# A change to a kernel

A Trainium2 kernel in raw Bass. Each change is traced through the code before it is run; then its result is given, and at the end why.

## The inputs

From the reference program:

~~~python
D_MODEL = 4096
BATCH = 1
SEQ = 256
DEPTH = 1
N_MIXERS = 2
N_ATTN_LAYERS = (DEPTH + N_MIXERS - 1) // N_MIXERS
N_POOL_LAYERS = DEPTH // N_MIXERS
HEAD_DIM = 128
N_HEADS = D_MODEL // HEAD_DIM
N_KV = 8
GROUP = N_HEADS // N_KV
Q_W = N_HEADS * HEAD_DIM
KV_W = N_KV * HEAD_DIM
ATTN_IN_W = 2 * Q_W + 2 * KV_W
WINDOW = 128
BLOCK = 128
ATTN_SCALE = HEAD_DIM ** -0.5
POOL_EXPAND = 2
POOL_W = POOL_EXPAND * D_MODEL
POOL_WINDOWS = (2, 4, 8, 16)
N_POOL_GROUPS = len(POOL_WINDOWS)
POOL_GW = POOL_W // N_POOL_GROUPS
PLE_DIM = 256
EPS = 1e-6
kernel_name = "hybrid_swa_pool_ple_encoder"
_drawn_inputs = setup_inputs
def setup_inputs(seed: int = 0) -> dict:
    key = jax.random.key(seed)
    ks = jax.random.split(key, 16)
    f32 = jnp.float32
    nrm = lambda k, shape, s: jax.random.normal(k, shape, f32) * s
    return {
        "x": nrm(ks[0], (BATCH, SEQ, D_MODEL), 1.0),
        "p": nrm(ks[1], (DEPTH, BATCH, SEQ, PLE_DIM), 1.0),
        "norm_g": 1.0 + nrm(ks[2], (DEPTH, D_MODEL), 0.02),
        "attn_w_in": nrm(ks[3], (N_ATTN_LAYERS, D_MODEL, ATTN_IN_W), D_MODEL ** -0.5),
        "attn_q_norm_g": 1.0 + nrm(ks[4], (N_ATTN_LAYERS, HEAD_DIM), 0.02),
        "attn_k_norm_g": 1.0 + nrm(ks[5], (N_ATTN_LAYERS, HEAD_DIM), 0.02),
        "attn_sink": nrm(ks[6], (N_ATTN_LAYERS, N_HEADS), 0.5),
        "attn_w_out": nrm(ks[7], (N_ATTN_LAYERS, Q_W, D_MODEL), Q_W ** -0.5),
        "pool_w_in": nrm(ks[8], (N_POOL_LAYERS, D_MODEL, 2 * POOL_W), D_MODEL ** -0.5),
        "pool_w_grp": nrm(ks[9], (N_POOL_LAYERS, N_POOL_GROUPS, POOL_GW, POOL_GW), POOL_GW ** -0.5),
        "pool_scale": 1.0 + nrm(ks[10], (N_POOL_LAYERS, POOL_W), 0.1),
        "pool_w_out": nrm(ks[11], (N_POOL_LAYERS, POOL_W, D_MODEL), POOL_W ** -0.5),
        "ple_norm_g": 1.0 + nrm(ks[12], (DEPTH, D_MODEL), 0.02),
        "ple_w_gate": nrm(ks[13], (DEPTH, D_MODEL, D_MODEL), D_MODEL ** -0.5),
        "ple_w_proj": nrm(ks[14], (DEPTH, PLE_DIM, D_MODEL), PLE_DIM ** -0.5),
    }
def setup_inputs(seed=0):
    import zlib
    import numpy as np
    out = dict(_drawn_inputs(seed))
    spreads = {}
    factors = {'norm_g': 8.0,
     'attn_q_norm_g': 8.0,
     'attn_k_norm_g': 8.0,
     'attn_sink': 5.96,
     'ple_norm_g': 64.0,
     'p': 3.717,
     'ple_w_gate': 5.554,
     'ple_w_proj': 3.706}
    for name, (base, spread) in spreads.items():
        noise = np.random.default_rng([zlib.crc32(name.encode()), seed]).standard_normal(out[name].shape)
        drawn = base * np.exp(spread * noise) if base else spread * noise
        out[name] = __import__('jax').numpy.asarray(drawn.astype(out[name].dtype))
    for name, factor in factors.items():
        out[name] = (out[name] * factor).astype(out[name].dtype)
    return out
~~~

## The kernel

This version passes the check below. Parts that the changes do not touch are left out, as marked.

~~~python
import concourse.bass as bass
from concourse import mybir
from contextlib import ExitStack
from dataclasses import dataclass
F32 = mybir.dt.float32
F32R = mybir.dt.float32r
I32 = mybir.dt.int32
ALU = mybir.AluOpType
ACT = mybir.ActivationFunctionType
X_AXIS = mybir.AxisListType.X
P = 128
SEQ = 256
D_MODEL = 4096
TOK = SEQ // P
KT = D_MODEL // P
N = 512
HEAD_DIM = 128
N_KV = 8
GROUP = 4
KV_W = N_KV * HEAD_DIM
Q_W = D_MODEL
PLE = 256
PLE_T = PLE // P
# ... lines 24 to 28 left out
RING = 4
AHEAD = RING
G_Q0 = 4
G_Z = lambda c: 5 + 2 * c
G_OUT = G_Z(N_KV - 1) + 1
NOUT = D_MODEL // N
PAIRS = NOUT // 2
# ... lines 36 to 38 left out
N_EXT = QUADS // 2 - 1
X_CHUNKS, Z_CHUNKS, Y_CHUNKS = (4, 6), (6, 8), (1, 4)
OUT_OPS, GATE_OPS = 12, 8
P1, P6, P5, P7 = 4, 5, 6, 7
# ... lines 43 to 56 stand in the diff
    pair: int
    pos: int
# ... lines 59 to 124 left out
        q.raw = min((0, 2, RING), key=lambda r: raw_free[r + 1])
# ... lines 126 to 131 left out
def encoder_layer(nc, x, xT, pT, norm_gT, w_in, q_gT, k_gT, sink, w_out, ple_gT, w_gate, w_proj, out):
    x = x[0]
    w_in, w_out, w_gate, w_proj, out = w_in[0], w_out[0], w_gate[0], w_proj[0], out[0]
    ctx = ExitStack()
    with ctx:
        def sb(name, shape, dt=F32):
            return ctx.enter_context(nc.sbuf_tensor(name, shape, dt))
        def sem(name):
            return ctx.enter_context(nc.semaphore(name))
        aT_hi = sb("aT_hi", [P, KT, SEQ], F32R)
        aT_lo = sb("aT_lo", [P, KT, SEQ], F32R)
        with ExitStack() as under:
            stage = under.enter_context(nc.sbuf_tensor("stage", [P, KT * SEQ], F32))
        sb("stage_low", [P, 4096])
        wp_hi, wp_lo = (sb(name, [P, PLE_T, N], F32R)[:, :, :] for name in ("wp_hi", "wp_lo"))
        ext_stage = sb("ext_stage", [P, 2, 1024], F32R)
        stage4 = stage[:, :].rearrange("q (c h n) -> q c h n", c=8, h=2)
        nextT = stage[:, :].rearrange("q (j t) -> q j t", t=SEQ)
        nextT4 = stage[:, :].rearrange("q (c a t) -> q c a t", a=4, t=SEQ)
        raw = sb("raw", [P, RING, 2 * N])
        w_hi = sb("w_hi", [P, RING, 2 * N], F32R)
        w_lo = sb("w_lo", [P, RING, 2 * N], F32R)
# ... lines 154 to 156 left out
        PT_hi, PT_lo = sb("PT_hi", [P, TOK, GROUP * P], F32R), sb("PT_lo", [P, TOK, GROUP * P], F32R)
# ... lines 158 to 169 left out
        ext_hi, ext_lo = sb("ext_hi", [P, N_EXT, 3, P], F32R), sb("ext_lo", [P, N_EXT, 3, P], F32R)
        sb("arena_mid", [P, 3328])
        ext_arena = sb("ext_arena", [P, 2, 1024], F32R)
# ... lines 173 to 177 left out
        S = at(5632, 1024).rearrange("q (h s) -> q h s", h=GROUP)
# ... lines 179 to 189 left out
        wp0_raw = [cc[:, b, :].rearrange("q (a n) -> q a n", a=PLE_T) for b in range(2)]
        u = at(9472, 512)
# ... lines 192 to 204 stand in the diff
            return copy_at.get(g, copy_at[G_Q0])
        def tile(t, b):
            return cc[:, t, b * N:(b + 1) * N]
        def pj(t, b):
            return stage4[:, 2 * t + b, 0, :]
        def x1r(m, t, b):
            return T[:, b, :] if (m, t) == (PAIRS - 1, 1) else stage4[:, b, 1, :]
# ... lines 212 to 228 left out
        bank = [ctx.enter_context(nc.psum_tensor(f"bank{i}", [P, N], F32)) for i in range(8)]
        acc = [bank[0:2], bank[2:4]]
        raw_in = [sem(f"raw_in{i}") for i in range(RING)]
# ... lines 232 to 238 stand in the diff
        ident_zero, ident_ready = sem("ident_zero"), sem("ident_ready")
        iota_ready, dist_f, dist_neg = sem("iota_ready"), sem("dist_f"), sem("dist_neg")
# ... lines 241 to 248 left out
        kv_hi, kv_lo = sem("kv_hi"), sem("kv_lo")
# ... lines 250 to 261 left out
        wp_in = [sem(f"wp_in{b}") for b in range(2)]
        wp_top, wp_split, proj_ps, pj_out = sem("wp_top"), sem("wp_split"), sem("proj_ps"), sem("pj_out")
# ... lines 264 to 270 stand in the diff
        raw_in += [sem(f"raw_in{k}") for k in (4, 5)]
        def pair_quads(s, m):
# ... lines 273 to 279 left out
        def _(sp):
            def load(h, i, w, col):
                if not (isinstance(h, int) and h < RING):
                    sp.wait_ge(lo_done, h - (RING - 1))
                src = w[2 * P * i:2 * P * (i + 1), bass.ds(col, N)].rearrange("(a q) n -> q a n", q=P)
                dst = raw[:, i % RING, :].rearrange("q (a n) -> q a n", a=2)
                sp.dma_start(dst, src).then_inc(raw_in[i % RING], 16)
# ... lines 287 to 289 left out
            def load_x(j, n, landed):
                src = xT[P * j:P * (j + n), :].rearrange("(j q) t -> q j t", q=P)
                sp.dma_start(nextT[:, j:j + n, :], src).then_inc(landed, 16)
            def load_keys(j):
                if j >= RING:
                    sp.wait_ge(lo_done, j - (RING - 1))
                sp.dma_start(raw[:, j % RING, :], w_in[P * j:P * (j + 1), Q_W:Q_W + KV_W]).then_inc(raw_in[j % RING], 16)
# ... lines 297 to 302 stand in the diff
            load_keys(2)
            sp.wait_ge(raw_in[1], 16)
            for j in range(3, KT):
                load_keys(j)
                if j in X_AFTER:
                    k = X_AFTER.index(j) + 1
# ... lines 309 to 316 left out
            def load_quad(q):
                w = w_out if q.stage == OUT else w_gate
                if q.pair == 0 and q.raw == RING:
                    sp.wait_ge(conv_lo, QUADS * (q.stage + 1))
                for h in range(2):
                    sp.wait_ge(lo_done, q.raw_free[h])
# ... lines 323 to 326 left out
                    else:
                        col = (2 * q.pair + b) * N
                        src = w[j * P:(j + 2) * P, col:col + N].rearrange("(a q) n -> q a n", q=P)
                        dst = dst.rearrange("q (a n) -> q a n", a=2)
                    sp.dma_start(dst, src).then_inc(raw_in[q.raw + h], 16)
# ... lines 332 to 345 left out
            def load_x1r(m, t):
# ... lines 347 to 352 left out
                else:
                    sp.wait_ge(out_ready, 4 * m + 2 * t)
                src = out[t * P:(t + 1) * P, m * 2 * N:(m + 1) * 2 * N].rearrange("q (b n) -> q b n", b=2)
                dst = T[:, 0:2, :] if (m, t) == (PAIRS - 1, 1) else stage4[:, 0:2, 1, :]
                sp.dma_start(dst, src).then_inc(x1r_in, 16)
            def store(m):
                sp.wait_ge(out_ready, 4 * m + 4)
                sp.dma_start(out[:, m * 2 * N:(m + 1) * 2 * N].rearrange("(t q) n -> q t n", q=P), cc).then_inc(out_stored, 16)
            for k, q in enumerate(loads):
# ... lines 362 to 369 left out
                elif n == 4 and s == GATE and m == 0:
                    sp.wait_ge(spilled, 16 * PAIRS)
                    sp.wait_ge(x1_tp, NOUT)
                    sp.wait_ge(x1_sq, 4 * PAIRS)
# ... lines 374 to 379 left out
                elif n == 13 and s == GATE:
                    load_x1r(m, 0)
                    if m < PAIRS - 1:
                        sp.wait_ge(wp_split, 2 * m + 2)
                        for b in range(2):
# ... lines 385 to 394 stand in the diff
            pool.wait_ge(ident_zero, 1)
# ... lines 396 to 427 left out
        def _(act):
            def hi_half(g, i):
                act.wait_ge(raw_in[i % RING], g * (16 * HALVES // RING) + 16 * (i // RING + 1))
                if not (isinstance(g, int) and g == 0 and i < RING):
                    act.wait_ge(pe_half, g * HALVES + (i - RING + 1))
                nc.scalar.activation(w_hi[:, i % RING, :], raw[:, i % RING, :], ACT.Copy).then_inc(hi_done, 1)
            def hi_seven(g, i, n):
                act.wait_ge(raw_in[i % RING], g * (16 * HALVES // RING) + 16 * (i // RING + 1))
                act.wait_ge(pe_half, g * HALVES + (i - RING + 1))
                nc.scalar.activation(w_hi[:, i % RING, B256:], raw[:, i % RING, B256:], ACT.Copy).then_inc(hi_done, 1)
                act.wait_ge(sum_step, n * 3 + 3)
                nc.scalar.activation(slot_hi[SEVEN_SLOT[i]], T7.rearrange("q k n -> q (k n)"), ACT.Copy)\
                  .then_inc(sum_hi, 1)
            def scaled_x(i):
                act.wait_ge(xT_lo, HALVES)
                for j in (2 * i, 2 * i + 1):
# ... lines 444 to 452 stand in the diff
            def scale_sums(g, n):
# ... lines 454 to 456 left out
                nc.scalar.activation(both[:, 0, B256:], copy7(g)[:, 0:B256], ACT.Copy, scale=r[:, 0:1])
                nc.scalar.activation(both[:, 0, 0:B256], both[:, 0, 0:B256], ACT.Copy, scale=r[:, 0:1])
# ... lines 459 to 465 stand in the diff
                act.wait_ge(x_landed[i // 2], 16)
                for jj in range(2):
                    j = 2 * i + jj
                    last = nc.scalar.activation(aT_hi[:, j, :], nextT[:, j, :], ACT.Copy, scale=g1T[:, j:j + 1])
                last.then_inc(xT_hi, 1)
            def x_squares(m):
# ... lines 472 to 474 left out
                nc.scalar.activation(xT_sq[m % 2], nextT[:, 8 * m:8 * m + 8, :], ACT.Square).then_inc(sq_ready, 1)
# ... lines 476 to 527 left out
            def ext_hi_part(s, chunks, count):
                lo, hi = chunks
# ... lines 530 to 539 left out
            def s1_hi(s):
                q = pair_quads(s, 0)[7]
                act.wait_ge(pe_half, ends(q, 1))
                lo, hi = Y_CHUNKS
# ... lines 544 to 590 left out
            def gate_sigmoids(m):
                for (t, b), op in (((0, 0), 1), ((0, 1), 4), ((1, 0), 7), ((1, 1), 8)):
                    act.wait_ge(evac, evac_base(GATE, m) + op)
                    nc.scalar.activation(tile(t, b), tile(t, b), ACT.Sigmoid, scale=r[:, t:t + 1]).then_inc(gate_ready, 1)
            def wp_hi_part(m, b):
                act.wait_ge(wp_in[b], 16 * m + 16)
                if m == 0:
                    q = pair_quads(OUT, PAIRS - 1)[QUADS - 1]
                    act.wait_ge(pe_half, ends(q, 1))
                    nc.scalar.activation(wp0_hi[b], wp0_raw[b], ACT.Copy).then_inc(wp_top, 1)
                else:
                    act.wait_ge(proj_ps, 2 * m + b)
                    act.wait_ge(conv_lo, 2 * QUADS)
                    nc.scalar.activation(wp_hi, wp_raw[b], ACT.Copy).then_inc(wp_top, 1)
            def pj_copy(m, b):
                act.wait_ge(proj_ps, 2 * m + b + 1)
                act.wait_ge(gated, 4 * m)
# ... lines 608 to 613 left out
            def first_tiles():
                act.wait_ge(x_first, 16)
                nc.scalar.activation(aT_hi[:, 0, :], nextT[:, 0, :], ACT.Copy, scale=g1T[:, 0:1]).then_inc(first_xhi, 1)
                act.wait_ge(w_first, 16)
                nc.scalar.activation(w_hi[:, 0, 0:N], raw[:, 0, 0:N], ACT.Copy).then_inc(first_hi, 1)
                act.wait_ge(raw_in[0], 16)
# ... lines 620 to 626 stand in the diff
                for j in (2 * i, 2 * i + 1):
                    hi_half(j // HALVES, j % HALVES)
# ... lines 629 to 636 left out
            for g in (2, 3, 4):
                for i in range(HALVES):
                    if g >= G_V1 and i in seven_steps(g):
                        hi_seven(g, i, seven_nth(g, i))
                    else:
                        hi_half(g, i)
                    if i == 8 and g <= 3:
                        k_transposed(g - 2)
                    elif i == 7 and g == 4:
# ... lines 646 to 655 stand in the diff
                        copy_products(g, g * HALVES + seven_steps(g)[-1] + 1)
            def attention(c, i):
                if i == 0:
                    scale_sums(G_Q0, c + 1)
# ... lines 660 to 673 left out
                elif i == 2:
                    z_sigmoid(c)
# ... lines 676 to 688 stand in the diff
                    if i == 5:
                        halve_bias(c)
                    elif i == 9:
# ... lines 692 to 697 stand in the diff
                attention(c, i)
                if i >= AHEAD:
                    if i < AHEAD + 8:
                        convert_hi(i - AHEAD, G_Z(c), go_T, (i - AHEAD) // 2 + 1)
# ... lines 702 to 741 left out
            for s in (OUT, GATE):
                for m in range(PAIRS):
                    for q in pair_quads(s, m):
                        pos = q.pos
                        for h in range(q.units):
# ... lines 747 to 795 left out
                            if s == GATE and (pos, h) == (14, 1):
                                if m < PAIRS - 1:
                                    wp_hi_part(m + 1, 0)
# ... lines 799 to 807 stand in the diff
                dve.wait_ge(hi_done, g * HALVES + (i + 1))
                nc.vector.tensor_tensor(w_lo[:, i % RING, :], raw[:, i % RING, :],
                                        w_hi[:, i % RING, :].bitcast(F32), ALU.subtract).then_inc(lo_done, 1)
            def sums_seven(g, i, n):
                dve.wait_ge(raw_in[i % RING], g * (16 * HALVES // RING) + 16 * (i // RING + 1))
                if not (isinstance(n, int) and n == 0):
                    dve.wait_ge(sum_lo, n)
                b = raw[:, i % RING, :].rearrange("q (k n) -> q k n", k=4)
                nc.vector.tensor_tensor(T7[:, 1:3, :], b[:, 1:3, :], b[:, 0:1, :].to_broadcast([P, 2, B256]), ALU.subtract)\
                  .then_inc(sum_step, 1)
                dve.wait_ge(sum_step, n * 3 + 1)
                nc.vector.tensor_tensor(T7[:, 0, :], b[:, 2, :], T7[:, 1, :], ALU.add).then_inc(sum_step, 1)
                dve.wait_ge(sum_step, n * 3 + 2)
                nc.vector.tensor_tensor(T7[:, 3, :], b[:, 3, :], T7[:, 0, :], ALU.subtract).then_inc(sum_step, 1)
            def lo_seven(g, i, n):
                dve.wait_ge(hi_done, g * HALVES + (i + 1))
                nc.vector.tensor_tensor(w_lo[:, i % RING, B256:], raw[:, i % RING, B256:],
                                        w_hi[:, i % RING, B256:].bitcast(F32), ALU.subtract).then_inc(lo_done, 1)
                dve.wait_ge(sum_hi, n + 1)
                nc.vector.tensor_tensor(slot_lo[SEVEN_SLOT[i]], T7.rearrange("q k n -> q (k n)"),
                                        slot_hi[SEVEN_SLOT[i]].bitcast(F32), ALU.subtract).then_inc(sum_lo, 1)
            def comb_x(i, n):
                dve.wait_ge(x_scaled, n + 1)
                a11, a21 = nextT[:, 2 * i, 0:P], nextT[:, 2 * i, P:2 * P]
                a12, a22 = nextT[:, 2 * i + 1, 0:P], nextT[:, 2 * i + 1, P:2 * P]
                nc.vector.scalar_tensor_tensor(a22, a21, -1.0, a22, ALU.mult, ALU.subtract).then_inc(comb_own, 1)
                dve.wait_ge(comb_own, 3 * n + 1)
                nc.vector.tensor_tensor(a21, a11, a21, ALU.subtract).then_inc(comb_own, 1)
                dve.wait_ge(comb_own, 3 * n + 2)
                nc.vector.scalar_tensor_tensor(a11, a22, -1.0, a11, ALU.mult, ALU.subtract).then_inc(comb_own, 1)
                dve.wait_ge(comb_own, 3 * n + 3)
# ... lines 839 to 847 stand in the diff
                dve.wait_ge(sum_lo, sevens)
                nc.vector.tensor_tensor(both[:, 1, 0:B256], bank[7][:, 0:B256], p1, ALU.add).then_inc(p_sums, 1)
                dve.wait_ge(p_sums, n * 4 + 1)
                nc.vector.tensor_tensor(both[:, 1, B256:], bank[7][:, B256:], both[:, 1, 0:B256], ALU.add).then_inc(p_sums, 1)
                nc.vector.tensor_tensor(both[:, 0, 0:B256], both[:, 1, 0:B256], p5, ALU.add).then_inc(p_sums, 1)
                dve.wait_ge(p_sums, n * 4 + 3)
                nc.vector.tensor_tensor(both[:, 1, 0:B256], both[:, 1, B256:], p5, ALU.add).then_inc(p_sums, 1)
            nc.vector.memset(kc_hi[:, :].bitcast(F32), 0.0).then_inc(warm_ready, 1)
# ... lines 856 to 858 left out
            nc.vector.scalar_tensor_tensor(dist, dist, -1.0, dist, ALU.mult, ALU.min).then_inc(dist_neg, 1)
# ... lines 860 to 875 left out
            nc.vector.tensor_tensor(w_lo[:, 0, 0:N], raw[:, 0, 0:N], w_hi[:, 0, 0:N].bitcast(F32), ALU.subtract)\
              .then_inc(first_lo, 1)
            dve.wait_ge(hi_done, 1)
            nc.vector.tensor_tensor(w_lo[:, 0, N:2 * N], raw[:, 0, N:2 * N], w_hi[:, 0, N:2 * N].bitcast(F32),
# ... lines 880 to 886 stand in the diff
                    last = x_low(j)
                last.then_inc(xT_lo, 1)
                for j in (2 * i, 2 * i + 1):
                    lo_half(j // HALVES, j % HALVES)
                if i in SQUARE_STEPS:
                    add_squares(SQUARE_STEPS.index(i))
# ... lines 893 to 910 left out
            def qk_squares(g):
                dve.wait_ge(acc_free, g + 1)
                flat = qk.rearrange("q t n -> q (t n)")
                nc.vector.tensor_tensor(squares, flat, flat, ALU.mult).then_inc(qk_sq, 1)
# ... lines 915 to 930 left out
            nc.vector.tensor_scalar(nsink[:, :], nsink[:, :], -1.0, None, ALU.mult).then_inc(nsink_ready, 1)
            for g in (2, 3, 4):
                e = g - 2
                for i in range(HALVES):
# ... lines 935 to 952 left out
                    elif i == 6 and g <= 3:
                        dve.wait_ge(qk_rstd, e + 1)
                        nc.vector.tensor_tensor(
                            qk.rearrange("q t (h n) -> q (t h) n", n=HEAD_DIM),
                            qk.rearrange("q t (h n) -> q (t h) n", n=HEAD_DIM),
                            rstd[:, :, :].rearrange("q t h -> q (t h)").unsqueeze(2)
# ... lines 959 to 972 stand in the diff
                    last = nc.vector.scalar_tensor_tensor(qT_lo[:, t, :], bank[4 + t][:, :], qgT[:, :],
                                                          qT_hi[:, t, :].bitcast(F32), ALU.mult, ALU.subtract)
# ... lines 975 to 987 left out
            def maxima(c, b):
# ... lines 989 to 995 left out
                nc.vector.tensor_tensor(sd[:, b, :], nm[:, b, :], sinks, ALU.subtract).then_inc(max_ready, 1)
# ... lines 997 to 1035 left out
            def gating(c, i):
# ... lines 1037 to 1044 left out
                elif i == 6:
                    dve.wait_ge(sz_tp, c + 1)
                    dve.wait_ge(o_ready, c * 2 + 2)
                    for jj in range(2):
                        heads = oT.rearrange("q b (h n) -> q h b n", h=GROUP)[:, 2 * jj:2 * jj + 2]
                        last = nc.vector.tensor_tensor(
                            nextT[:, bass.ds(c * 4 + 2 * jj, 2), :].rearrange("q h (b n) -> q h b n", b=TOK),
                            bank[4 + jj][:, :].rearrange("q (h b n) -> q h b n", h=2, b=TOK), heads, ALU.mult)
                    last.then_inc(go_T, 1)
            def convert_lo(k, i):
# ... lines 1055 to 1076 stand in the diff
                attention(c, i)
                if i >= AHEAD:
                    if i < AHEAD + 8:
                        convert_lo(i - AHEAD + 1, i - AHEAD)
            def lo_unit(q, h):
                dve.wait_ge(hi_done, ends(q, h))
                dst, top = slot_lo[q.slots[h]], slot_hi[q.slots[h]].bitcast(F32)
                if q.strassen and h == 0:
                    dst, top, src = dst[:, 0:N], top[:, 0:N], raw_set(q.raw)[:, 0, 0:N]
# ... lines 1086 to 1089 left out
                nc.vector.tensor_tensor(dst, src, top, ALU.subtract).then_inc(lo_done, 1)
            def weight_sums_1(q):
                for h in range(2):
                    dve.wait_ge(raw_in[q.raw + h], q.raw_count)
                dve.wait_ge(lo_done, q.sums_free)
                if q.pair == 0 and q.i == strassen_from(q.stage, 0):
                    dve.wait_ge(ext_done, 3 * q.stage + 3)
                elif q.stage == GATE and q.i == strassen_from(GATE, q.pair):
                    dve.wait_ge(evac, evac_base(GATE, q.pair - 1) + GATE_OPS)
                both = raw_set(q.raw)
                nc.vector.tensor_tensor(T[:, 1:3, :], both[:, :, N:2 * N],
                                        both[:, 0, :].rearrange("q (b n) -> q b n", b=2), ALU.subtract).then_inc(t_done, 1)
            def weight_sums_2(q):
                b21, b22 = raw_set(q.raw)[:, 1, 0:N], raw_set(q.raw)[:, 1, N:2 * N]
                dve.wait_ge(t_done, 3 * q.nth + 1)
                nc.vector.tensor_tensor(T[:, 0, :], b22, T[:, 1, :], ALU.subtract).then_inc(t_done, 1)
                dve.wait_ge(t_done, 3 * q.nth + 2)
                nc.vector.tensor_tensor(T[:, 3, :], b21, T[:, 0, :], ALU.subtract).then_inc(t_done, 1)
            def combos(s, chunks, count):
                lo, hi = chunks
                base = 9 * s + 3 * (count - 1)
                part = combos_of[chunks].rearrange("q (e k t) -> q e k t", k=3, t=P)
# ... lines 1112 to 1124 left out
            def ext_lo_part(s, chunks, count):
                lo, hi = chunks
# ... lines 1127 to 1132 left out
            def s1_lo(s):
                lo, hi = Y_CHUNKS
# ... lines 1135 to 1239 left out
            def gate_products(m):
                dve.wait_ge(pj_out, 2 * m + 2)
                for k, (t, b) in enumerate(TILES):
                    dve.wait_ge(gate_ready, 4 * m + k + 1)
                    nc.vector.tensor_tensor(tile(t, b), pj(t, b), tile(t, b), ALU.mult).then_inc(gated, 1)
            def outputs(m, t):
                dve.wait_ge(x1r_in, 16 * (2 * m + t + 1))
                for b in range(2):
                    dve.wait_ge(gated, 4 * m + 2 * t + b + 1)
                    nc.vector.tensor_tensor(tile(t, b), x1r(m, t, b), tile(t, b), ALU.add).then_inc(out_ready, 1)
            def wp_lo_part(m, b):
                dve.wait_ge(wp_top, 2 * m + b + 1)
                if m == 0:
                    dst, src, top = wp0_lo[b], wp0_raw[b], wp0_hi[b]
                else:
                    dst, src, top = wp_lo, wp_raw[b], wp_hi
                nc.vector.tensor_tensor(dst, src, top.bitcast(F32), ALU.subtract).then_inc(wp_split, 1)
            def row_means():
                dve.wait_ge(x1_sq, 4 * PAIRS)
                nc.vector.tensor_reduce(ssr[:, :], ss1[:, :, :], X_AXIS, ALU.add).then_inc(ss_sum, 1)
# ... lines 1260 to 1266 stand in the diff
                x11, x12, x21, x22 = tile(0, 0), tile(0, 1), tile(1, 0), tile(1, 1)
                dve.wait_ge(p1_out, PAIRS + 1)
# ... lines 1269 to 1271 left out
                add_bank(x12, P5, x22, ALU.add)
                add_bank(x21, P7, x22, ALU.add)
# ... lines 1274 to 1296 stand in the diff
                    for q in qs:
                        pos = q.pos
# ... lines 1299 to 1342 left out
            last_sum_of(0)
            last_sum_of(1)
            last_product(0)
            last_output(0)
            last_product(1)
# ... lines 1348 to 1357 stand in the diff
                for jj in range(2):
                    whi = w_hi[:, i % RING, jj * N:(jj + 1) * N]
                    wlo = w_lo[:, i % RING, jj * N:(jj + 1) * N]
                    for t in range(TOK):
                        ahi, alo = hi_of(jj, t), lo_of(jj, t)
                        nc.tensor.matmul(outs[t][:, :], ahi, wlo, start=first and jj == 0, stop=False)
                        nc.tensor.matmul(outs[t][:, :], ahi, whi, start=False, stop=False)
                        last = nc.tensor.matmul(outs[t][:, :], alo, whi, start=False, stop=final and jj == 1)
                last.then_inc(pe_half, 1)
            def a_tile(j, t):
                return aT_hi[:, j, t * P:(t + 1) * P], aT_lo[:, j, t * P:(t + 1) * P]
            def half(g, i, pair):
# ... lines 1370 to 1376 stand in the diff
                shi, slo = slot_hi[SEVEN_SLOT[i]], slot_lo[SEVEN_SLOT[i]]
# ... lines 1378 to 1387 stand in the diff
                    if products7 is summed:
                        pe.wait_ge(sum_lo, n + 1)
                    for ps, (ahi, alo), hi, lo, k, begins, closes in products7:
                        cols = slice(k * B256, (k + 1) * B256)
                        nc.tensor.matmul(ps, ahi, lo[:, cols], start=begins, stop=False)
                        nc.tensor.matmul(ps, ahi, hi[:, cols], start=False, stop=False)
                        last = nc.tensor.matmul(ps, alo, hi[:, cols], start=False, stop=closes)
                last.then_inc(pe_half, 1)
# ... lines 1396 to 1406 left out
                last.then_inc(done, 1)
# ... lines 1408 to 1418 stand in the diff
                        nc.tensor.matmul(ps, ahi, wlo[:, cols], start=j == 0, stop=False)
                        nc.tensor.matmul(ps, ahi, whi[:, cols], start=False, stop=False)
                        last = nc.tensor.matmul(ps, alo, whi[:, cols], start=False, stop=j == KT - 1)
                last.then_inc(pe_half, 1)
            pe.wait_ge(warm_ready, 1)
# ... lines 1424 to 1434 left out
            for g in (2, 3, 4):
# ... lines 1436 to 1439 left out
                for i in range(HALVES):
                    if g >= G_V1 and i in seven_steps(g):
# ... lines 1442 to 1448 stand in the diff
                    else:
# ... lines 1450 to 1455 left out
            def scores(c, b):
                if b == 0:
                    pe.wait_ge(kv_lo, c + 1)
# ... lines 1459 to 1485 left out
            def attention(c, i):
                if i == 1:
                    pe.wait_ge(acc_free, c * 2 + G_Z(0))
# ... lines 1489 to 1501 left out
            def gating(c, i):
                if i == 3:
# ... lines 1504 to 1510 stand in the diff
                    half(g, i, 1)
                    attention(c, i)
# ... lines 1513 to 1522 stand in the diff
                half(G_Z(c), i, 1)
                attention(c, i)
            def ext_tile(i, k):
                e = (i - 3) // 2
                return ext_hi[:, e, k, :], ext_lo[:, e, k, :]
            def bank_ready(s, m, k):
                if (s, m) == (OUT, 0):
# ... lines 1530 to 1533 left out
                    else:
                        pe.wait_ge(go_T, N_KV)
# ... lines 1536 to 1555 left out
            def dense_unit(q, h, touched, total):
                pe.wait_ge(lo_done, ends(q, h))
                whi, wlo = slot_hi[q.slots[h]], slot_lo[q.slots[h]]
# ... lines 1559 to 1570 left out
            def tile_quad(q, touched, total):
                pe.wait_ge(lo_done, ends(q, 1))
                for t in range(TOK):
                    for h in range(2):
                        whi, wlo = slot_hi[q.slots[h]], slot_lo[q.slots[h]]
# ... lines 1576 to 1579 left out
            def strassen_unit(q, h, touched, total):
# ... lines 1581 to 1589 left out
                whi, wlo = slot_hi[q.slots[h]], slot_lo[q.slots[h]]
# ... lines 1591 to 1601 left out
            def projection(m, b):
                pe.wait_ge(wp_split, 2 * m + b + 1)
                if m == 0:
                    pe.wait_ge(x1_T, NOUT)
                    pe.wait_ge(pT_split, 1)
                    whi, wlo = wp0_hi[b], wp0_lo[b]
                else:
                    pe.wait_ge(evac, evac_base(GATE, m - 1) + GATE_OPS)
                    whi, wlo = wp_hi, wp_lo
# ... lines 1611 to 1680 left out
~~~

## The check

Each version is built for the chip and then run in the instruction-level simulator with its race detector on. The run must end, and the outputs must be finite and agree with the reference within bounds. A version can fail by a data race, a semaphore race, a deadlock, NaN or inf, wrong values, a read of memory that it has not written, or a refusal by the build. The simulator fills memory that was never written with NaN and refuses most reads of bytes that still belong to an earlier tile.

## Change 1, to the kernel above

~~~diff
--- before.py
+++ after.py
@@ -43,14 +43,19 @@
 LAST_FAST = QUADS - 3
 SQUARE_STEPS = (6, 8, 9, 11, 12, 14, 15)
 WARM = 20
+LAST_PARTS = ((0, 0, 0, N), (1, 0, 0, N), (0, 1, 0, N), (1, 1, 0, N // 2), (1, 1, N // 2, N))
 X_AFTER = (3, 4, 6, 10, 14, 18, 22)
-G_V1, SEVEN = 3, {3: (5, 8, 11), 4: (2, 5, 8, 11)}
+G_V1, SEVEN = 3, {3: (6, 8, 10, 12), 4: (2, 4, 6, 8, 10, 12)}
+COMBINED = (8, 10, 12, 6, 4, 2)
+LIES_OVER = {6: 8, 4: 10, 2: 12}
+MOVE_C = N_KV // 2
+NQ7 = len(SEVEN[4])
 B256 = 256
-SEVEN_SLOT = {2: 4, 5: 5, 8: 4, 11: 5}
+SEVEN_SLOT = {2: 4, 4: 5, 6: 4, 8: 5, 10: 4, 12: 5}
 def seven_steps(g):
     return SEVEN.get(g, SEVEN[G_Q0])
 def seven_nth(g, i):
-    return seven_steps(g).index(i) + (0 if g == G_V1 else 3)
+    return seven_steps(g).index(i) + (0 if g == G_V1 else len(SEVEN[G_V1]))
 @dataclass
 class Quad:
     stage: int
@@ -192,13 +197,17 @@
         u_gate = T[:, 0, :]
         wp_raw = [stage4[:, 2:4, 1, :], at(9472, 1024).rearrange("q (a n) -> q a n", a=PLE_T)]
         p_in = u.rearrange("q (j t) -> q j t", j=PLE_T)
-        ext_at = {2: ext_stage[:, 0, :], 5: ext_stage[:, 1, :], 8: ext_arena[:, 0, :], 11: ext_arena[:, 1, :]}
+        ext_at = {2: ext_stage[:, 0, :], 8: ext_stage[:, 1, :], 10: ext_arena[:, 0, :], 12: ext_arena[:, 1, :],
+                  6: wp_hi.rearrange("q a n -> q (a n)"), 4: wp_lo.rearrange("q a n -> q (a n)")}
+        ext_at = {i: (e[:, 0:4 * P], e[:, 4 * P:8 * P]) for i, e in ext_at.items()}
+        hi_flat, lo_flat = (e[:, :, :, :].rearrange("q e k t -> q (e k t)") for e in (ext_hi, ext_lo))
+        moved_at = {6: (hi_flat[:, 0:512], hi_flat[:, 512:1024]), 4: (hi_flat[:, 2048:2560], lo_flat[:, 384:896])}
         T7 = at(5632, 1024).rearrange("q (k n) -> q k n", k=4)
         sums_at = {G_V1: stage[:, 0:1024], G_Q0: at(5632, 1024)}
         copy_at = {G_V1: stage[:, 3072:3584], G_Q0: at(7680, 512)}
-        def ext7(i, k):
-            e = ext_at[i]
-            return e[:, k * P:(k + 1) * P], e[:, 4 * P + k * P:4 * P + (k + 1) * P]
+        def ext7(i, k, moved):
+            top, low = moved_at[i] if moved and i in moved_at else ext_at[i]
+            return top[:, k * P:(k + 1) * P], low[:, k * P:(k + 1) * P]
         def sums7(g):
             return sums_at.get(g, sums_at[G_Q0]).rearrange("q (t n) -> q t n", t=TOK)
         def copy7(g):
@@ -232,7 +241,8 @@
         hi_done, lo_done = sem("hi_done"), sem("lo_done")
         pe_half = sem("pe_half")
         acc_free = sem("acc_free")
-        x_first, x_second, w_first, warm_ready = sem("x_first"), sem("x_second"), sem("w_first"), sem("warm_ready")
+        x_first, x_second, w_first, w_second = sem("x_first"), sem("x_second"), sem("w_first"), sem("w_second")
+        warm_ready, second_hi, second_lo = sem("warm_ready"), sem("second_hi"), sem("second_lo")
         first_hi, first_lo, first_xhi, first_xlo = sem("first_hi"), sem("first_lo"), sem("first_xhi"), sem("first_xlo")
         x_landed = [sem(f"x_landed{i}") for i in range(KT // 4)]
         g1_landed, vec_landed, sink_landed = sem("g1_landed"), sem("vec_landed"), sem("sink_landed")
@@ -264,7 +274,7 @@
         x1r_in, gate_ready, gated, out_ready = sem("x1r_in"), sem("gate_ready"), sem("gated"), sem("out_ready")
         out_stored, last_sum = sem("out_stored"), sem("last_sum")
         x_scaled, x_comb, comb_own = sem("x_scaled"), sem("x_comb"), sem("comb_own")
-        comb_hi, comb_lo = sem("comb_hi"), sem("comb_lo")
+        comb_hi, comb_lo, ext_moved = sem("comb_hi"), sem("comb_lo"), sem("ext_moved")
         sum_step, sum_hi, sum_lo = sem("sum_step"), sem("sum_hi"), sem("sum_lo")
         p_copied, p_sums, p_scaled = sem("p_copied"), sem("p_sums"), sem("p_scaled")
         table, loads = plan()
@@ -297,6 +307,8 @@
             load_x(0, 1, x_first)
             sp.dma_start(raw[:, 0, 0:N], w_in[0:P, Q_W:Q_W + N]).then_inc(w_first, 16)
             load_x(1, 1, x_second)
+            sp.dma_start(raw[:, 1, 0:N], w_in[P:2 * P, Q_W:Q_W + N]).then_inc(w_second, 16)
+            sp.dma_start(raw[:, 1, N:2 * N], w_in[P:2 * P, Q_W + N:Q_W + 2 * N]).then_inc(raw_in[1], 16)
             sp.wait_ge(w_first, 16)
             load_x(2, 2, x_landed[0])
             sp.wait_ge(raw_in[0], 16)
@@ -385,10 +397,11 @@
                             load_wp(m + 1, b, wp_raw[b])
             m = PAIRS - 1
             load_x1r(m, 1)
-            for k, (t, b) in enumerate(((0, 0), (1, 0), (0, 1), (1, 1))):
+            for k, (t, b, lo, hi) in enumerate(LAST_PARTS):
                 sp.wait_ge(out_ready, 4 * m + k + 1)
-                sp.dma_start(out[t * P:(t + 1) * P, (2 * m + b) * N:(2 * m + b + 1) * N], tile(t, b)).then_inc(out_stored, 16)
-            sp.wait_ge(out_stored, 16 * (PAIRS - 1) + 64)
+                col = (2 * m + b) * N
+                sp.dma_start(out[t * P:(t + 1) * P, col + lo:col + hi], tile(t, b)[:, lo:hi]).then_inc(out_stored, 16)
+            sp.wait_ge(out_stored, 16 * (PAIRS - 1) + 80)
         @block.gpsimd
         def _(pool):
             pool.memset(ident[:, :], 0.0).then_inc(ident_zero, 1)
@@ -444,9 +457,18 @@
                     last = nc.scalar.activation(nextT[:, j, :], nextT[:, j, :], ACT.Copy, scale=g1T[:, j:j + 1])
                 last.then_inc(x_scaled, 1)
             def comb_high(i):
-                act.wait_ge(x_comb, (2, 5, 8, 11).index(i) + 1)
-                nc.scalar.activation(ext_at[i][:, 0:4 * P],
+                act.wait_ge(x_comb, COMBINED.index(i) + 1)
+                if i in LIES_OVER:
+                    act.wait_ge(comb_lo, COMBINED.index(LIES_OVER[i]) + 1)
+                nc.scalar.activation(ext_at[i][0],
                                      nextT[:, 2 * i:2 * i + 2, :].rearrange("q j t -> q (j t)"), ACT.Copy).then_inc(comb_hi, 1)
+            def move_combinations():
+                act.wait_ge(comb_lo, len(COMBINED))
+                act.wait_ge(kv_lo, MOVE_C)
+                for i in (6, 4):
+                    for part in range(2):
+                        last = nc.scalar.activation(moved_at[i][part], ext_at[i][part].bitcast(F32), ACT.Copy)
+                last.then_inc(ext_moved, 1)
             def copy_products(g, end):
                 act.wait_ge(pe_half, end)
                 nc.scalar.activation(copy7(g), bank[6][:, :], ACT.Copy).then_inc(p_copied, 1)
@@ -459,7 +481,6 @@
                 nc.scalar.activation(both[:, 1, :], both[:, 1, :], ACT.Copy, scale=r[:, 1:2]).then_inc(p_scaled, 1)
             act.dma_start(g1T[:, :], norm_gT).then_inc(g1_landed, 16)
             act.dma_start(raw[:, 0, N:2 * N], w_in[0:P, Q_W + N:Q_W + 2 * N]).then_inc(raw_in[0], 16)
-            act.dma_start(raw[:, 1, :], w_in[P:2 * P, Q_W:Q_W + KV_W]).then_inc(raw_in[1], 16)
             act.wait_ge(consts_ready, 1)
             nc.scalar.activation(sd[:, 0, 0:1], ones[:, :], ACT.Copy).then_inc(table_loaded, 1)
             def xT_hi_pair(i):
@@ -620,7 +641,10 @@
                 nc.scalar.activation(w_hi[:, 0, N:2 * N], raw[:, 0, N:2 * N], ACT.Copy).then_inc(hi_done, 1)
                 act.wait_ge(x_second, 16)
                 nc.scalar.activation(aT_hi[:, 1, :], nextT[:, 1, :], ACT.Copy, scale=g1T[:, 1:2]).then_inc(xT_hi, 1)
-                hi_half(0, 1)
+                act.wait_ge(w_second, 16)
+                nc.scalar.activation(w_hi[:, 1, 0:N], raw[:, 1, 0:N], ACT.Copy).then_inc(second_hi, 1)
+                act.wait_ge(raw_in[1], 16)
+                nc.scalar.activation(w_hi[:, 1, N:2 * N], raw[:, 1, N:2 * N], ACT.Copy).then_inc(hi_done, 1)
             first_tiles()
             for i in range(1, HALVES):
                 xT_hi_pair(i)
@@ -646,10 +670,10 @@
                         act.wait_ge(qk_T, 2)
                         act.wait_ge(acc_free, 4)
                         split_kv(0)
-                    if g == 2 and i in (3, 4, 5, 6):
-                        scaled_x((2, 5, 8, 11)[i - 3])
-                    elif g == 2 and i in (10, 11, 12, 13):
-                        comb_high((2, 5, 8, 11)[i - 10])
+                    if g == 2 and 2 <= i < 8:
+                        scaled_x(COMBINED[i - 2])
+                    elif g == 2 and 9 <= i < 15:
+                        comb_high(COMBINED[i - 9])
                     elif g == 4 and i == 0:
                         scale_sums(G_V1, 0)
                     if g >= G_V1 and i == HALVES - 1:
@@ -676,13 +700,13 @@
             def halve_bias(c):
                 act.wait_ge(scores_sb, c * 2 + 2)
                 nc.scalar.activation(bias, bias, ACT.Copy, scale=0.5).then_inc(bias_ready, 1)
-            with act.Fori(0, N_KV - 1) as c:
+            def head_group(c):
                 for i in range(HALVES):
                     hi_half(c * 2 + G_Z(0), i)
                     attention(c, i)
                 for i in range(HALVES):
                     if i in seven_steps(G_Z(0) + 1):
-                        hi_seven(c * 2 + (G_Z(0) + 1), i, c * 4 + (4 + seven_nth(G_Z(0) + 1, i)))
+                        hi_seven(c * 2 + (G_Z(0) + 1), i, c * NQ7 + (NQ7 + seven_nth(G_Z(0) + 1, i)))
                     else:
                         hi_half(c * 2 + (G_Z(0) + 1), i)
                     gating(c, i)
@@ -692,6 +716,11 @@
                         split_kv(c + 1)
                 act.wait_ge(go_T, c + 1)
                 copy_products(G_Q0, (c * 2 + (G_Z(0) + 1)) * HALVES + seven_steps(G_Q0)[-1] + 1)
+            with act.Fori(0, MOVE_C) as c:
+                head_group(c)
+            move_combinations()
+            with act.Fori(MOVE_C, N_KV - 1) as c:
+                head_group(c)
             c = N_KV - 1
             for i in range(HALVES):
                 hi_half(G_Z(c), i)
@@ -799,9 +828,10 @@
                                 else:
                                     copy_last_p1()
             m = PAIRS - 1
-            for k, (t, b) in enumerate(((0, 0), (1, 0), (0, 1), (1, 1))):
+            for k, (t, b, lo, hi) in enumerate(LAST_PARTS):
                 act.wait_ge(last_sum, k + 1)
-                nc.scalar.activation(tile(t, b), tile(t, b), ACT.Sigmoid, scale=r[:, t:t + 1]).then_inc(gate_ready, 1)
+                part = tile(t, b)[:, lo:hi]
+                nc.scalar.activation(part, part, ACT.Sigmoid, scale=r[:, t:t + 1]).then_inc(gate_ready, 1)
         @block.vector
         def _(dve):
             def lo_half(g, i):
@@ -839,9 +869,8 @@
                 nc.vector.tensor_tensor(a12, a12, a11, ALU.subtract).then_inc(x_comb, 1)
             def comb_low(i, n):
                 dve.wait_ge(comb_hi, n + 1)
-                nc.vector.tensor_tensor(ext_at[i][:, 4 * P:],
-                                        nextT[:, 2 * i:2 * i + 2, :].rearrange("q j t -> q (j t)"),
-                                        ext_at[i][:, 0:4 * P].bitcast(F32), ALU.subtract).then_inc(comb_lo, 1)
+                nc.vector.tensor_tensor(ext_at[i][1], nextT[:, 2 * i:2 * i + 2, :].rearrange("q j t -> q (j t)"),
+                                        ext_at[i][0].bitcast(F32), ALU.subtract).then_inc(comb_lo, 1)
             def add_products(g, n, sevens):
                 both, p1, p5 = sums7(g), copy7(g)[:, 0:B256], copy7(g)[:, B256:]
                 dve.wait_ge(p_copied, n + 1)
@@ -880,7 +909,12 @@
                                     ALU.subtract).then_inc(lo_done, 1)
             dve.wait_ge(xT_hi, 1)
             x_low(1).then_inc(xT_lo, 1)
-            lo_half(0, 1)
+            dve.wait_ge(second_hi, 1)
+            nc.vector.tensor_tensor(w_lo[:, 1, 0:N], raw[:, 1, 0:N], w_hi[:, 1, 0:N].bitcast(F32), ALU.subtract)\
+              .then_inc(second_lo, 1)
+            dve.wait_ge(hi_done, 2)
+            nc.vector.tensor_tensor(w_lo[:, 1, N:2 * N], raw[:, 1, N:2 * N], w_hi[:, 1, N:2 * N].bitcast(F32),
+                                    ALU.subtract).then_inc(lo_done, 1)
             for i in range(1, HALVES):
                 dve.wait_ge(xT_hi, i + 1)
                 for j in (2 * i, 2 * i + 1):
@@ -959,14 +993,14 @@
                                 .to_broadcast([P, TOK * GROUP, HEAD_DIM]), ALU.mult).then_inc(k_normed, 1)
                     elif i == 8 and g == 4:
                         split_kv(0)
-                    if g == 2 and i in (7, 8, 9, 10):
-                        comb_x((2, 5, 8, 11)[i - 7], i - 7)
-                    elif g == 2 and i in (11, 12, 13, 14):
-                        comb_low((2, 5, 8, 11)[i - 11], i - 11)
+                    if g == 2 and 7 <= i < 13:
+                        comb_x(COMBINED[i - 7], i - 7)
+                    if g == 2 and 10 <= i < 16:
+                        comb_low(COMBINED[i - 10], i - 10)
                     if g >= G_V1 and i + 1 in seven_steps(g):
                         sums_seven(g, i + 1, seven_nth(g, i + 1))
                     elif g >= G_V1 and i == HALVES - 1:
-                        add_products(g, g - G_V1, 3 if g == G_V1 else 7)
+                        add_products(g, g - G_V1, len(SEVEN[G_V1]) + (g - G_V1) * NQ7)
             def q_lo(c):
                 dve.wait_ge(qk_T, c + 3)
                 for t in range(TOK):
@@ -1055,22 +1089,28 @@
                 dve.wait_ge(conv_hi, k)
                 nc.vector.tensor_tensor(aT_lo[:, 2 * i:2 * i + 2, :], nextT[:, 2 * i:2 * i + 2, :],
                                         aT_hi[:, 2 * i:2 * i + 2, :].bitcast(F32), ALU.subtract).then_inc(conv_lo, 1)
-            with dve.Fori(0, N_KV - 1) as c:
+            def head_group(c, moved):
                 for i in range(HALVES):
                     lo_half(c * 2 + G_Z(0), i)
                     attention(c, i)
                 g = G_Z(0) + 1
                 for i in range(HALVES):
                     if i in seven_steps(g):
-                        lo_seven(c * 2 + g, i, c * 4 + (4 + seven_nth(g, i)))
+                        lo_seven(c * 2 + g, i, c * NQ7 + (NQ7 + seven_nth(g, i)))
                     else:
                         lo_half(c * 2 + g, i)
+                    if moved and i == 6:
+                        dve.wait_ge(ext_moved, 1)
                     gating(c, i)
                     if i == 10:
                         split_kv(c + 1)
                     if i + 1 in seven_steps(g):
-                        sums_seven(c * 2 + g, i + 1, c * 4 + (4 + seven_nth(g, i + 1)))
-                add_products(G_Q0, c + 2, c * 4 + 11)
+                        sums_seven(c * 2 + g, i + 1, c * NQ7 + (NQ7 + seven_nth(g, i + 1)))
+                add_products(G_Q0, c + 2, c * NQ7 + (len(SEVEN[G_V1]) + 2 * NQ7))
+            with dve.Fori(0, MOVE_C) as c:
+                head_group(c, False)
+            with dve.Fori(MOVE_C, N_KV - 1) as c:
+                head_group(c, True)
             c = N_KV - 1
             for i in range(HALVES):
                 lo_half(G_Z(c), i)
@@ -1260,7 +1300,6 @@
                 dve.wait_ge(ss_sum, 1)
                 nc.vector.tensor_scalar(ssr[:, :], ssr[:, :], 1.0 / D_MODEL, EPS, ALU.mult, ALU.add)\
                   .then_inc(mean_ready, 1)
-            LAST = ((0, 0), (1, 0), (0, 1), (1, 1))
             def last_products_added():
                 m = PAIRS - 1
                 e = evac_base(GATE, m)
@@ -1274,23 +1313,26 @@
                 dve.wait_ge(evac, e + 3)
                 add_bank(x22, P5, x21, ALU.add)
             def last_sum_of(k):
-                t, b = LAST[k]
+                t, b, lo, hi = LAST_PARTS[k]
                 if k == 0:
                     dve.wait_ge(evac, evac_base(GATE, PAIRS - 1) + 4)
                 dve.wait_ge(pe_half, ends(pair_quads(GATE, PAIRS - 1)[QUADS - 2 + b], t))
-                nc.vector.tensor_tensor(tile(t, b), bank[t + 2 * b][:, :], tile(t, b), ALU.add).then_inc(last_sum, 1)
+                part = tile(t, b)[:, lo:hi]
+                nc.vector.tensor_tensor(part, bank[t + 2 * b][:, lo:hi], part, ALU.add).then_inc(last_sum, 1)
             def last_product(k):
-                t, b = LAST[k]
+                t, b, lo, hi = LAST_PARTS[k]
                 if k == 0:
                     dve.wait_ge(pj_out, 2 * PAIRS)
                 dve.wait_ge(gate_ready, 4 * (PAIRS - 1) + k + 1)
-                nc.vector.tensor_tensor(tile(t, b), pj(t, b), tile(t, b), ALU.mult).then_inc(gated, 1)
+                part = tile(t, b)[:, lo:hi]
+                nc.vector.tensor_tensor(part, pj(t, b)[:, lo:hi], part, ALU.mult).then_inc(gated, 1)
             def last_output(k):
-                t, b = LAST[k]
+                t, b, lo, hi = LAST_PARTS[k]
                 if k == 0:
                     dve.wait_ge(x1r_in, 32 * PAIRS)
                 dve.wait_ge(gated, 4 * (PAIRS - 1) + k + 1)
-                nc.vector.tensor_tensor(tile(t, b), x1r(PAIRS - 1, t, b), tile(t, b), ALU.add).then_inc(out_ready, 1)
+                part = tile(t, b)[:, lo:hi]
+                nc.vector.tensor_tensor(part, x1r(PAIRS - 1, t, b)[:, lo:hi], part, ALU.add).then_inc(out_ready, 1)
             for s in (OUT, GATE):
                 for m in range(PAIRS):
                     qs = pair_quads(s, m)
@@ -1348,10 +1390,13 @@
             last_sum_of(2)
             last_output(1)
             last_product(2)
+            last_output(2)
             last_sum_of(3)
-            last_output(2)
+            last_sum_of(4)
             last_product(3)
             last_output(3)
+            last_product(4)
+            last_output(4)
         @block.tensor
         def _(pe):
             def products(outs, hi_of, lo_of, i, first, final):
@@ -1370,7 +1415,7 @@
                 pe.wait_ge(lo_done, g * HALVES + (i + 1))
                 products(acc[pair], lambda jj, t: aT_hi[:, 2 * i + jj, t * P:(t + 1) * P],
                          lambda jj, t: aT_lo[:, 2 * i + jj, t * P:(t + 1) * P], i, i == 0, i == HALVES - 1)
-            def half_seven(g, i, pair, n):
+            def half_seven(g, i, pair, n, moved=False):
                 steps = seven_steps(g if isinstance(g, int) else G_Q0)
                 first, final = i == steps[0], i == steps[-1]
                 whi, wlo = w_hi[:, i % RING, B256:], w_lo[:, i % RING, B256:]
@@ -1378,10 +1423,10 @@
                 left, right = slice(0, B256), slice(B256, 2 * B256)
                 own = ((bank[6][:, left], a_tile(2 * i, 0), whi, wlo, 0, first, False),
                        (acc[pair][0][:, right], a_tile(2 * i + 1, 0), whi, wlo, 2, False, False),
-                       (acc[pair][0][:, left], ext7(i, 2), whi, wlo, 1, False, False))
-                summed = ((bank[7][:, left], ext7(i, 0), shi, slo, 0, first, False),
-                          (bank[6][:, right], ext7(i, 3), shi, slo, 1, False, final),
-                          (bank[7][:, right], ext7(i, 1), shi, slo, 2, False, final),
+                       (acc[pair][0][:, left], ext7(i, 2, moved), whi, wlo, 1, False, False))
+                summed = ((bank[7][:, left], ext7(i, 0, moved), shi, slo, 0, first, False),
+                          (bank[6][:, right], ext7(i, 3, moved), shi, slo, 1, False, final),
+                          (bank[7][:, right], ext7(i, 1, moved), shi, slo, 2, False, final),
                           (acc[pair][1][:, right], a_tile(2 * i + 1, 1), shi, slo, 3, False, False))
                 pe.wait_ge(lo_done, g * HALVES + (i + 1))
                 for products7 in (own, summed):
@@ -1408,11 +1453,13 @@
             def keys(j):
                 whi, wlo = w_hi[:, j % RING, :], w_lo[:, j % RING, :]
                 pe.wait_ge(first_xlo if j == 0 else xT_lo, j // 2 + 1)
-                if j:
+                if j > 1:
                     pe.wait_ge(lo_done, j + 1)
                 for b in range(2):
-                    if j == 0:
-                        pe.wait_ge(lo_done if b else first_lo, 1)
+                    if j <= 1 and b == 1:
+                        pe.wait_ge(lo_done, j + 1)
+                    elif j <= 1:
+                        pe.wait_ge(second_lo if j else first_lo, 1)
                     for t in range(TOK):
                         ahi, alo = aT_hi[:, j, t * P:(t + 1) * P], aT_lo[:, j, t * P:(t + 1) * P]
                         ps, cols = bank[4 + 2 * b + t][:, :], slice(b * N, (b + 1) * N)
@@ -1442,7 +1489,7 @@
                         if i == seven_steps(g)[0]:
                             if g == G_V1:
                                 pe.wait_ge(acc_free, 2)
-                                pe.wait_ge(comb_lo, 4)
+                                pe.wait_ge(comb_lo, len(COMBINED))
                             else:
                                 pe.wait_ge(p_scaled, 1)
                         half_seven(g, i, g % 2, seven_nth(g, i))
@@ -1504,7 +1551,7 @@
                     pe.wait_ge(acc_free, c * 2 + (G_Z(0) + 1))
                     pe.wait_ge(o_ready, c * 2 + 2)
                     transpose_columns(sg, bank[4:6], sz_tp)
-            with pe.Fori(0, N_KV - 1) as c:
+            def head_group(c, moved):
                 g = c * 2 + G_Z(0)
                 pe.wait_ge(acc_free, g - 1)
                 for i in range(HALVES):
@@ -1513,10 +1560,16 @@
                 pe.wait_ge(acc_free, g)
                 for i in range(HALVES):
                     if i in seven_steps(G_Q0):
-                        half_seven(g + 1, i, 0, c * 4 + (4 + seven_nth(G_Z(0) + 1, i)))
+                        if moved and i == seven_steps(G_Q0)[0]:
+                            pe.wait_ge(ext_moved, 1)
+                        half_seven(g + 1, i, 0, c * NQ7 + (NQ7 + seven_nth(G_Z(0) + 1, i)), moved)
                     else:
                         half(g + 1, i, 0)
                     gating(c, i)
+            with pe.Fori(0, MOVE_C) as c:
+                head_group(c, False)
+            with pe.Fori(MOVE_C, N_KV - 1) as c:
+                head_group(c, True)
             c = N_KV - 1
             pe.wait_ge(acc_free, G_Z(c) - 1)
             for i in range(HALVES):
~~~

### Trace

1. Hunks in order.
- Constants: LAST_PARTS has five parts. SEVEN becomes {3:(6,8,10,12), 4:(2,4,6,8,10,12)}. New: COMBINED, LIES_OVER, MOVE_C=4, NQ7=6, SEVEN_SLOT.
- Views: ext_at gains wp_hi and wp_lo; moved_at lies in ext_hi/ext_lo; ext7 takes `moved`.
- Semaphores w_second, second_hi, second_lo, ext_moved.
- SP: the key rows of tile 1 load as two halves. Five final stores, final wait +80.
- ACT: comb_high waits for LIES_OVER; move_combinations; one DMA removed; first_tiles; new steps in g=2; loop split in two; five sigmoids.
- DVE: comb_low, first tiles, steps in g=2, n counts, a wait for ext_moved, split loop, five-part tail.
- PE: half_seven(moved), keys, comb_lo count, split loop.

2. Start-up, tile 1. The removed ACT DMA gave raw_in[1] 16. Now the left half gives w_second 16 and the right half raw_in[1] 16, so later raw_in[1] counts stand. ACT reads the left half after w_second (second_hi), the right after raw_in[1] (hi_done becomes 2). DVE waits second_hi, writes w_lo left, waits `hi_done, 2`, and increments lo_done to 2. PE keys(1) takes second_lo for b=0 and lo_done 2 for b=1. Could slot 1 be reloaded early? load_keys(5) waits lo_done 2, which follows both DVE reads on DVE's strict FIFO, and DVE's own waits cover both ACT reads. Closed.

3. Where does ext_at lie? `stage` is 8192 words and is released from `under` before `stage_low` (4096 words) is allocated. wp_hi then fits stage 4096:5120 (nextT tiles 16-19), wp_lo 5120:6144 (tiles 20-23), ext_stage 6144:8192 (tiles 24-31). LIES_OVER agrees: ext_at[6] is over combination 8 (tiles 16,17), ext_at[4] over 10 (tiles 20,21), ext_at[2] over 12 (tiles 24,25). Each waits on comb_lo of the covered one: 1, 2, 3. ext_at[8] covers tiles 28-31, whose DVE reads ended before `xT_lo, HALVES`, which scaled_x awaits and x_comb follows.

4. Does the g=2 schedule deadlock? ACT scales n=0..5 at i=2..7; DVE comb_x(n) runs at i=7+n; ACT comb_high(n) at 9+n; DVE comb_low(n) at 10+n. Trip n=0: 2, 7, 9, 10. n=3: comb_high at ACT i=12 waits comb_lo 1, from DVE i=10. n=5: ACT i=14 waits comb_lo 3, from DVE i=12, which needs comb_hi 3 from ACT i=11. DVE i=15 ends with comb_lo 6. At DVE i=10..12 both comb_x and comb_low run, hence the second `if`. comb_own stays 3 per n in order. No cycle.

5. G_V1 copies bank 6 to stage 3072:3584, which is now combination 6's tiles 12,13. Is that early? copy_products(3) waits for the step-12 pe_half, and PE's first seven in g=3 waits comb_lo 6, so the last DVE reader is done. Closed.

6. Counts of n. g=3 gives 0..3, g=4 gives 4..9. In the loop n = 6c+6+4+idx = 6c+10+idx: c=0 gives 10..15, c=6 gives 46..51. add_products waits sum_lo 4, 10, then 16+6c; after c=0 sum_lo is 16, after c=6 it is 52. sum_step goes 3n+1..3n+3. All agree.

7. Slots 4 and 5 alternate at spacing two, so a slot returns after four steps. hi_seven waits pe_half g*16+i-3, meaning step i-4 is complete: for step 6 that is step 2, the earlier user of slot 4. At step 2 of a group it means step 14 of the previous group, past 10 and 12. slot_lo follows through sum_hi. T7 is single; sums_seven waits sum_lo n, after ACT and DVE have both used it. The raw reads in sums_seven precede that step's lo_done. Closed.

8. When are wp_hi and wp_lo overwritten? DVE gating i=6 writes nextT tiles 4c..4c+3. c=0..3 touches 0-15 only. c=4 hits tiles 16-19, c=5 20-23, c=6 24-27 (ext_at[2]).
For c=4 DVE first waits ext_moved 1; ACT's move reads are done by then. PE reads of c=3 precede PE's transposes at c=4 i=3, whose sz_tp 5 DVE awaits; the Trainium skill says matmuls complete in program order.
For c=6, step 2's read of ext_at[2] precedes the i=3 transposes, so sz_tp 7 covers it. ext_at[8] is hit only at c=7, which has no sevens. Step 8 of c=6 is before it.

9. move_combinations writes hi_flat 0:1024, 2048:2560 and lo_flat 384:896. hi_flat reaches at least 2560, so N_EXT is at least 7; with 7, lo_flat 384:896 is arena 3072:3584. Whose bytes are these? The K/V definitions are left out. The offsets fit K of heads 0-3 (1024 words) and V of heads 0-3 in two token tiles, and the wait `kv_lo, MOVE_C` fits their last read. DVE reaches kv_lo 4 in c=2, so ACT cannot hang there. PE waits ext_moved at step 2 of c=4, before moved steps 4 and 6. Split_kv of head 4 or later reads other columns under that layout.
The next writer of ext_hi on ACT comes after copy_products of c=6, which waits for PE's step 12. DVE's add_products waits p_copied likewise. Copying fp32r values through an fp32 view into fp32r keeps them. ACT operands are SBUF only, so legal.

10. PE accumulation: acc is started at i=0 by half, and sevens begin at 6 or 2, so start flags hold. Bank 6 and bank 7 start at the first seven and close at 12, which copy_products' `seven_steps(...)[-1]` also names.

11. scaled_x now alters chunk 3 (tiles 24,25) too. x_squares calls are left out, but scaled_x waits `xT_lo, HALVES`, and DVE's last x_low follows its own wait for sq_ready 4 in add_squares at i=14, so the ACT squares are complete before scaled_x overwrites those tiles.

12. Tail. last_sum, gate_ready, gated and out_ready rise in the order 0..4 in every producer: sums 0,1,2,3,4; products 0..4; outputs 0..4. Parts 3 and 4 are disjoint column halves of tile(1,1). ACT's sigmoid of part k waits last_sum k+1, issued before the product that waits for it. For example product(2) follows sum(2). Stores add 5*16=80, matching the final wait. Closed.

13. Precision: more steps go by seven products, all with hi/lo split; the added rounding is at the size already present. Space is unchanged, since all new views alias.

14. Forecast: no fault follows from the printed lines. The riskiest access is the c=4 gating write over wp_hi, closed by `dve.wait_ge(ext_moved, 1)` with the sz_tp wait. The remaining doubt is the left-out arena layout behind moved_at and the earlier ext_arena writes. A pass is expected.

Verdict before the run: it passes the check (chance of passing: 83 in 100).

### Result

The version passed the check. It also gave the right result on a Trainium2 chip.

## Why change 1 passed

A near version failed with a data race:

~~~text
RaceCondition: Single-core race (core 0)
WRITE(PT_hi) without proper synchronization with prior op READ(PT_hi) which is PE instruction #737, but this WRITE is only synchronized with PE instructions through #725.
Prior Instruction I-7403 :  PE Matmult out=[dt.float32@bank7_set:[[512, 128], [1, 256]]] in=[dt.float32r@PT_hi_set:[[1024, 128], [1, 256]], dt.float32r@ext_stage_set+1536:[[2048, 128], [1, 128]]] start_tensor_calc=False stop_tensor_calc=False tile_size=(128, 128) tile_position=(0, 0) 
[cut]
~~~

From that version to this one:

~~~diff
--- before.py
+++ after.py
@@ -46,10 +46,11 @@
 LAST_PARTS = ((0, 0, 0, N), (1, 0, 0, N), (0, 1, 0, N), (1, 1, 0, N // 2), (1, 1, N // 2, N))
 X_AFTER = (3, 4, 6, 10, 14, 18, 22)
-G_V1, SEVEN = 3, {3: (6, 8, 10, 11), 4: (2, 4, 6, 8, 10, 11)}
-COMBINED = (2, 8, 10, 11, 6, 4)
+G_V1, SEVEN = 3, {3: (6, 8, 10, 12), 4: (2, 4, 6, 8, 10, 12)}
+COMBINED = (8, 10, 12, 6, 4, 2)
+LIES_OVER = {6: 8, 4: 10, 2: 12}
 MOVE_C = N_KV // 2
 NQ7 = len(SEVEN[4])
 B256 = 256
-SEVEN_SLOT = {2: 4, 4: 5, 6: 4, 8: 5, 10: 4, 11: 5}
+SEVEN_SLOT = {2: 4, 4: 5, 6: 4, 8: 5, 10: 4, 12: 5}
 def seven_steps(g):
     return SEVEN.get(g, SEVEN[G_Q0])
@@ -197,5 +198,5 @@
         wp_raw = [stage4[:, 2:4, 1, :], at(9472, 1024).rearrange("q (a n) -> q a n", a=PLE_T)]
         p_in = u.rearrange("q (j t) -> q j t", j=PLE_T)
-        ext_at = {2: ext_stage[:, 0, :], 8: ext_stage[:, 1, :], 10: ext_arena[:, 0, :], 11: ext_arena[:, 1, :],
+        ext_at = {2: ext_stage[:, 0, :], 8: ext_stage[:, 1, :], 10: ext_arena[:, 0, :], 12: ext_arena[:, 1, :],
                   6: wp_hi.rearrange("q a n -> q (a n)"), 4: wp_lo.rearrange("q a n -> q (a n)")}
         ext_at = {i: (e[:, 0:4 * P], e[:, 4 * P:8 * P]) for i, e in ext_at.items()}
@@ -458,8 +459,6 @@
             def comb_high(i):
                 act.wait_ge(x_comb, COMBINED.index(i) + 1)
-                if i == 6:
-                    act.wait_ge(comb_lo, COMBINED.index(8) + 1)
-                elif i == 4:
-                    act.wait_ge(comb_lo, COMBINED.index(11) + 1)
+                if i in LIES_OVER:
+                    act.wait_ge(comb_lo, COMBINED.index(LIES_OVER[i]) + 1)
                 nc.scalar.activation(ext_at[i][0],
                                      nextT[:, 2 * i:2 * i + 2, :].rearrange("q j t -> q (j t)"), ACT.Copy).then_inc(comb_hi, 1)
~~~

The break point is reuse of the two sum slots. `hi_seven` writes `slot_hi[SEVEN_SLOT[i]]` after `act.wait_ge(pe_half, g * HALVES + (i - RING + 1))`. With RING = 4 that proves PE finished step i-4, and no later step. The rule, from the code, is that one slot's users must lie at least four steps apart. Here `SEVEN_SLOT = {2: 4, 4: 5, 6: 4, 8: 5, 10: 4, 12: 5}` keeps exactly four: step 12 waits for g*16+9, which includes step 8.

The near version had step 11 share slot 5 with step 8. Its wait, g*16+8, ended at step 7. The message fits: the prior matmul writes bank7's first 256 columns and reads PT_hi with ext_stage+1536. That is `ext_at[8]`, offset 1024+512, the low part for k=0 in step 8. If #725 is step 7's last matmul, #737 is the twelfth of step 8: nine in `own`, then the third of the first `summed` product. The message is cut before the writer; ACT's step-11 copy into slot 5 is likely.

The parent used the same wait, protected by its spacing: steps 5 and 11 in slot 5, and 2 and 8 in slot 4, are six apart. No chip run of the near version is shown.

The trace in hindsight. Step 7 decided it: "a slot returns after four steps", with the wait proving step i-4 complete. That is the margin the near version lost. Recounting: step 6 waits past step 2, step 12 past step 8, step 2 past step 14 of the previous group.

Step 1 only mislabels `SEVEN_SLOT` as new, when it is an existing table with new entries. Step 14 ranked the wp_hi overwrite as riskiest; the near run failed at the slots that step 7 closed.

Step 9 rested on the left-out K/V layout and later ext_hi writers, step 11 on the left-out calls of `x_squares`, and step 7 on the left-out slot tables. The pass settles those doubts for the simulated run; the right chip result is consistent with it.

To carry over. When steps that share a double-used slot are respaced, subtract the step numbers within each slot and compare with how far back the writer's wait proves the reader finished; here the spacing must be at least RING.
